# A change to a kernel

A Trainium2 kernel in raw Bass. Each change is traced through the code before it is run; then its result is given, and at the end why.

## The inputs

From the reference program:

~~~python
D_MODEL = 1024
BATCH = 1
SEQ = 512
DEPTH = 2
N_MIXERS = 2
HEAD_DIM = 64
SWA_Q_HEADS = D_MODEL // HEAD_DIM
SWA_KV_HEADS = SWA_Q_HEADS // 4
SWA_GROUP = SWA_Q_HEADS // SWA_KV_HEADS
SWA_WINDOW = 128
FOX_HEADS = D_MODEL // HEAD_DIM
BLOCK = 128
ROPE_THETA = 500000.0
ROT_DIM = HEAD_DIM // 4
N_EXPERTS = 16
N_GROUPS = 4
EXPERTS_PER_GROUP = N_EXPERTS // N_GROUPS
TOP_K = 2
D_EXPERT = D_MODEL // 4
ALPHA = (2.0 * DEPTH) ** 0.25
BETA = (8.0 * DEPTH) ** -0.25
LN_EPS = 1e-5
NEG = -1e30
N_SWA_LAYERS = (DEPTH + 1) // 2
N_FOX_LAYERS = DEPTH // 2
SWA_IN = (SWA_Q_HEADS + 2 * SWA_KV_HEADS) * HEAD_DIM
FOX_IN = 3 * FOX_HEADS * HEAD_DIM + FOX_HEADS
kernel_name = "hybrid_swa_sink_fox_deepnorm_group_moe"
_drawn_inputs = setup_inputs
def setup_inputs(seed: int = 0) -> dict:
    key = jax.random.key(seed)
    ks = jax.random.split(key, 20)
    f32 = jnp.float32
    nrm = lambda k, shape, s: jax.random.normal(k, shape, f32) * s
    qk_cols_swa = (SWA_Q_HEADS + SWA_KV_HEADS) * HEAD_DIM
    v_cols_swa = SWA_KV_HEADS * HEAD_DIM
    swa_w_in = jnp.concatenate([
        nrm(ks[1], (N_SWA_LAYERS, D_MODEL, qk_cols_swa), D_MODEL ** -0.5),
        nrm(ks[2], (N_SWA_LAYERS, D_MODEL, v_cols_swa), D_MODEL ** -0.5 * BETA)], axis=-1)
    fox_hd = FOX_HEADS * HEAD_DIM
    fox_w_in = jnp.concatenate([
        nrm(ks[5], (N_FOX_LAYERS, D_MODEL, 2 * fox_hd), D_MODEL ** -0.5),
        nrm(ks[6], (N_FOX_LAYERS, D_MODEL, fox_hd), D_MODEL ** -0.5 * BETA),
        nrm(ks[7], (N_FOX_LAYERS, D_MODEL, FOX_HEADS), 0.5 * D_MODEL ** -0.5)], axis=-1)
    return {
        "x": jax.random.normal(ks[0], (BATCH, SEQ, D_MODEL), f32),
        "ln_gain": 1.0 + nrm(ks[3], (DEPTH, 2, D_MODEL), 0.02),
        "ln_bias": nrm(ks[4], (DEPTH, 2, D_MODEL), 0.02),
        "swa_w_in": swa_w_in,
        "swa_sinks": nrm(ks[8], (N_SWA_LAYERS, SWA_Q_HEADS), 0.5),
        "swa_w_o": nrm(ks[9], (N_SWA_LAYERS, SWA_Q_HEADS * HEAD_DIM, D_MODEL), (SWA_Q_HEADS * HEAD_DIM) ** -0.5 * BETA),
        "fox_w_in": fox_w_in,
        "fox_b_f": jax.random.uniform(ks[10], (N_FOX_LAYERS, FOX_HEADS), f32, 1.0, 6.0),
        "fox_w_o": nrm(ks[11], (N_FOX_LAYERS, fox_hd, D_MODEL), fox_hd ** -0.5 * BETA),
        "w_router": nrm(ks[12], (D_MODEL, N_EXPERTS), D_MODEL ** -0.5),
        "b_router": nrm(ks[13], (N_EXPERTS,), 0.01),
        "w_gate": nrm(ks[14], (DEPTH, N_EXPERTS, D_MODEL, D_EXPERT), D_MODEL ** -0.5),
        "w_up": nrm(ks[15], (DEPTH, N_EXPERTS, D_MODEL, D_EXPERT), D_MODEL ** -0.5),
        "w_down": nrm(ks[16], (DEPTH, N_EXPERTS, D_EXPERT, D_MODEL), D_EXPERT ** -0.5 * BETA),
    }
def setup_inputs(seed=0):
    import zlib
    import numpy as np
    out = dict(_drawn_inputs(seed))
    spreads = {}
    factors = {'swa_sinks': 7.719}
    for name, (base, spread) in spreads.items():
        noise = np.random.default_rng([zlib.crc32(name.encode()), seed]).standard_normal(out[name].shape)
        drawn = base * np.exp(spread * noise) if base else spread * noise
        out[name] = __import__('jax').numpy.asarray(drawn.astype(out[name].dtype))
    for name, factor in factors.items():
        out[name] = (out[name] * factor).astype(out[name].dtype)
    return out
~~~

## The kernel

This version passes the check below. Parts that the changes do not touch are left out, as marked.

~~~python
import concourse.bass as bass
from concourse import mybir
from contextlib import ExitStack
P = 128
SEQ, D = 512, 1024
HD = 64
NH = D // HD
NKV = NH // 4
WINDOW = 128
NT = SEQ // P
KC = D // P
BLK = 512
NE, NG, TOPK = 16, 4, 2
EPG = NE // NG
F = D // 4
# ... lines 16 to 18 left out
ALPHA = (2.0 * DEPTH) ** 0.25
# ... lines 20 to 22 left out
CAP = 96
OVF = (SEQ * TOPK - 1) // CAP
SLOTS = (NE + OVF) * CAP
# ... lines 26 to 28 left out
RING = 4
SLOT_WORDS = KC * BLK + FC * D
IN_BLOCKS = (3, 6)
OUT_BLOCKS = 2
IN_USE = (0, IN_BLOCKS[0] + OUT_BLOCKS + NE)
OUT_USE = tuple(IN_USE[l] + IN_BLOCKS[l] for l in range(DEPTH))
IN_ORDER = ((2, 0, 1), (4, 5, 0, 1, 2, 3))
EXP_USE = tuple(OUT_USE[l] + OUT_BLOCKS for l in range(DEPTH))
# ... lines 37 to 42 stand in the diff
    ctx = ExitStack()
    with ctx:
        def sb(name, shape, dt=fp32):
            return ctx.enter_context(nc.sbuf_tensor(name, shape, dt))
        base = -(-nc.sbuf_base // 32) * 32
        xres = sb("xres", [P, NT, D])
        xT = sb("xT", [P, KC, SEQ])
        ring = sb("ring", [P, RING, SLOT_WORDS])
        lnp = sb("lnp", [P, 2, D])
        ident = sb("ident", [P, P])
        before_b = sb("before_b", [P, P], bf16)
        ones_b = sb("ones_b", [P, P], bf16)
        asn_b = sb("asn_b", [P, NT * NE], bf16)
        band = sb("band", [P, 2, P])
        causal_b = sb("causal_b", [P, P], bf16)
        ident_b = sb("ident_b", [P, P], bf16)
        cs = sb("cs", [P, NT, 2, ROT])
        sink = sb("sink", [P, NH])
        wr = sb("wr", [P, KC, NE])
        wf = sb("wf", [P, KC, NH])
        br = sb("br", [P, NE])
        bf = sb("bf", [NH, 1])
        stats = sb("stats", [P, NT, 2, 6])
        mv = sb("mv", [P, NT, 2])
        veps = sb("veps", [P, NT])
        rstd = sb("rstd", [P, NT])
        mhalf = sb("mhalf", [P, NT])
        nmax = sb("nmax", [P, 2, NT, 2])
        rsum = sb("rsum", [P, 2, NT, 2])
        esink = sb("esink", [P, 2, NT, 2])
# ... lines 73 to 78 stand in the diff
        def area(at, n, pattern=None, **kw):
            a = arena[:, at:at + n]
            return a.rearrange(pattern, **kw) if pattern else a
        QT = area(0, PAIRS * SEQ, "p (h t) -> p h t", h=PAIRS)
        KT = area(4096, PAIRS * SEQ, "p (h t) -> p h t", h=PAIRS)
        V = area(8192, NT * D, "p (t n) -> p t n", t=NT)
        sp = area(12288, 4 * SEQ, "p (b n) -> p b n", b=4)
        pT = area(14336, 2 * SEQ, "p (b n) -> p b n", b=2)
        heads_out = area(15360, 2 * SEQ, "p (b n) -> p b n", b=2)
        rtmp = area(16384, 2 * 8 * ROT, "p (a n) -> p a n", a=2)
        tok = area(6144, 2 * BLK, "p (b n) -> p b n", b=2)
        V0 = area(7168, NT * F, "p (t n) -> p t n", t=NT)
        zeros = lnp[:, 0, :]
        ones, before = area(14352, P), area(14352 + P, P)
        cb = lnp[:, :, :].rearrange("p b (h n) -> p b h n", h=2)
        fz = area(4096, 4 * SEQ, "p (k n) -> p k n", k=4)
        def small(at, *shape):
            n = 1
            for s in shape:
                n *= s
            a = area(at, n)
            if len(shape) == 2:
                return a.rearrange("p (a b) -> p a b", a=shape[0])
            if len(shape) == 3:
# ... lines 103 to 108 stand in the diff
        red = small(14640, 10, NT)
# ... lines 110 to 117 stand in the diff
        jo = sb("jo", [P, OVF])
        places = sb("places", [P, CAP])
        xe = area(0, 4 * D, "p (b n) -> p b n", b=4)
        xeT = area(4096, 2 * KC * CAP, "p (b c n) -> p b c n", b=2, c=KC)
        ssb = area(6144, 2 * F, "p (b n) -> p b n", b=2)
        hsb = area(6656, 2 * F, "p (b n) -> p b n", b=2)
        hT = area(7168, 2 * FC * CAP, "p (b c n) -> p b c n", b=2, c=FC)
        ysb = area(7680, 2 * D, "p (b n) -> p b n", b=2)
        gy = area(0, 4 * D, "p (b k n) -> p b k n", b=2, k=2)
        xT_at = base + 4 * NT * D
        ring_at = xT_at + 4 * KC * SEQ
        attn_high = nc.alloc_sbuf_tensor_at("attn_high", [P, KC, SEQ], fp32r, offset=xT_at)
        attn_low = nc.alloc_sbuf_tensor_at("attn_low", [P, KC, SEQ], fp32r, offset=arena_at)
        def behind_block(name, slot, shape):
            return nc.alloc_sbuf_tensor_at(name, shape, fp32r, offset=ring_at + 4 * (slot * SLOT_WORDS + KC * BLK))
# ... lines 133 to 138 stand in the diff
        def split(use, pair, c):
# ... lines 140 to 145 stand in the diff
        xs_t = xs.rearrange("(e p) d -> e p d", p=CAP)
        ys_t = ys.rearrange("(e p) d -> e p d", p=CAP)
        sems = {}
        def S(name):
            if name not in sems:
                sems[name] = ctx.enter_context(nc.semaphore(name))
            return sems[name]
        def chain(eng, name):
            n = [0]
            def link(ins):
                n[0] += 1
                ins.then_inc(S(name), 1)
                eng.wait_ge(S(name), n[0])
            return link
        def slot_in(k):
            return ring[:, k % RING, 0:KC * BLK].rearrange("p (c n) -> p c n", c=KC)
        def slot_down(k):
            return ring[:, k % RING, KC * BLK:SLOT_WORDS].rearrange("p (c n) -> p c n", c=FC)
        def weights_here(eng, k, more=0):
            eng.wait_ge(S(f"w_loaded{k % RING}"), ring_count(k) + more)
        def n_dmas(k):
            return 3 if any(EXP_USE[l] <= k < EXP_USE[l] + NE for l in range(DEPTH)) else 1
        def ring_count(k):
            return 16 * sum(n_dmas(j) for j in range(k % RING, k + 1, RING))
# ... lines 170 to 176 left out
        def _(eng):
            def load_x(t):
                eng.dma_start(xres[:, t, :], x[0, t * P:(t + 1) * P, :]).then_inc(S(f"x_in{t}"), 16)
# ... lines 180 to 189 left out
            def load_block(k, src):
                if k >= RING:
                    wait_used(k - RING)
                eng.dma_start(slot_in(k), src.rearrange("(c p) n -> p c n", p=P)).then_inc(S(f"w_loaded{k % RING}"), 16)
# ... lines 194 to 202 left out
            for l, (w_in, w_o) in enumerate(((swa_w_in[0], swa_w_o[0]), (fox_w_in[0], fox_w_o[0]))):
                for j in range(IN_BLOCKS[l]):
# ... lines 205 to 209 left out
                    if l == 0 and j == 0:
# ... lines 211 to 216 left out
                        eng.dma_start(wf[:, :, :], fox_w_in[0][:, 3 * D:3 * D + NH].rearrange("(c p) n -> p c n", p=P)).then_inc(S("const_in"), 16)
# ... lines 218 to 221 left out
                for u in range(OUT_BLOCKS):
                    k = EXP_USE[l] + u
                    wait_used(k - RING)
# ... lines 225 to 231 left out
                with eng.Fori(1, NE // RING) as i:
                    for u in range(RING):
                        k = EXP_USE[l] + u
                        eng.wait_ge(S(f"y_done{l}"), RING * i + u - (RING - 1))
                        load_expert(k, l, RING * i + u, S(f"w_loaded{k % RING}"))
                eng.wait_ge(S(f"routed{l}"), 1)
                n_ovf = eng.value_load(ovf_id[0:1, OVF:OVF + 1], min_val=0, max_val=OVF)
                k = EXP_USE[l] + NE
                with eng.If(n_ovf > 0):
                    wait_used(k - RING)
                    with eng.Fori(0, OVF) as j:
                        e = eng.value_load(ovf_id[0:1, bass.ds(j, 1)], min_val=0, max_val=NE - 1)
                        eng.wait_ge(S(f"ov_turn{l}"), OV_STEPS * (j + 1))
                        load_expert(k, l, e, S(f"ov_in{l}"))
                        eng.dma_start(xe[0:CAP, 0, :], xs_t[j + NE]).then_inc(S(f"ov_in{l}"), 16)
                        eng.wait_ge(S(f"ov_turn{l}"), OV_STEPS * (j + 1) + 11)
                        eng.dma_start(ys_t[j + NE], ysb[0:CAP, 0, :]).then_inc(S(f"ov_stored{l}"), 16)
            for t in range(NT):
                eng.wait_ge(S(f"x_ready{l}1"), t + 1)
                eng.dma_start(out[0, t * P:(t + 1) * P, :], xres[:, t, :]).then_inc(S("out_done"), 16)
            eng.wait_ge(S("out_done"), 16 * NT)
        @block.gpsimd
        def _(eng):
            link = chain(eng, "pool_step")
            link(eng.memset(ident[:, :], 0.0))
            eng.affine_select(out=ident[:, :], in_=ident[:, :], compare_op=ALU.not_equal, fill=1.0,
                              base=0, pattern=[[-1, P]], channel_multiplier=1).then_inc(S("ident"), 1)
            eng.wait_ge(S("ident"), 1)
            link(eng.memset(ones, 1.0))
            link(eng.affine_select(out=before, in_=ones, compare_op=ALU.is_ge, fill=0.0,
                                   base=-1, pattern=[[1, P]], channel_multiplier=-1))
            link(eng.memset(band[:, :, :], 0.0))
            link(eng.affine_select(out=band[:, 0, :], in_=band[:, 0, :], compare_op=ALU.is_ge, fill=NEG / SCALE,
                                   base=-1, pattern=[[1, P]], channel_multiplier=-1))
            link(eng.affine_select(out=band[:, 1, :], in_=band[:, 1, :], compare_op=ALU.is_ge, fill=NEG / SCALE,
                                   base=0, pattern=[[-1, P]], channel_multiplier=1))
            link(eng.iota(w4[:, :], [[-1, NG]], base=NG, channel_multiplier=0, allow_small_or_imprecise_dtypes=True))
            link(eng.iota(w16[:, :], [[-1, NE]], base=NE, channel_multiplier=0, allow_small_or_imprecise_dtypes=True))
            link(eng.iota(e_cap[:, :], [[CAP, NE]], base=0, channel_multiplier=0, allow_small_or_imprecise_dtypes=True))
            link(eng.iota(jo[:, :], [[1, OVF]], base=0, channel_multiplier=0, allow_small_or_imprecise_dtypes=True))
            link(eng.iota(places[:, :], [[1, CAP]], base=0, channel_multiplier=0, allow_small_or_imprecise_dtypes=True))
            link(eng.memset(mhalf[:, :], -0.5))
            link(eng.tensor_copy(before_b[:, :], before))
# ... lines 275 to 288 stand in the diff
            def norm_rstd(l, w, gather=None):
                for t in range(NT):
                    eng.wait_ge(S(f"ln_stats{l}{w}"), t + 1)
                    link(eng.tensor_scalar(veps[:, t:t + 1], mv[:, t, 1:2], LN_EPS, None, ALU.add))
# ... lines 293 to 295 left out
                if w == 0:
                    eng.wait_ge(S(f"x_ready{l}{w}"), NT)
# ... lines 298 to 301 left out
            for l in range(DEPTH):
# ... lines 303 to 314 left out
                    if l == 1 and hp + 2 < PAIRS:
                        eng.wait_ge(S("sp_ready"), 2 * STEPS * l + 2 * NT * (hp + 1))
                        load_bias(hp + 2)
                if l == 1:
# ... lines 319 to 333 stand in the diff
                def gather(t):
                    if t >= 2:
                        eng.wait_ge(S(f"mixed{l}"), t - 1)
                    for k in range(TOPK):
                        eng.indirect_dma_start(gy[:, t % 2, k, :], None, ys,
                                               bass.IndirectOffsetOnAxis(ap=pos[:, t, k:k + 1], axis=0)).then_inc(S(f"gy_in{l}{t % 2}"), 16)
# ... lines 340 to 343 left out
        def _(eng):
            def turn_x(t, a):
                if a == "in":
                    eng.wait_ge(S(f"x_in{t}"), 16)
                else:
                    eng.wait_ge(S(f"x_ready{a}"), t + 1)
# ... lines 350 to 352 left out
                for c in range(KC):
                    mm = eng.transpose(bank[3 + c // 4][:, (c % 4) * P:(c % 4 + 1) * P],
                                       xres[:, t, c * P:(c + 1) * P], ident[:, :])
                mm.then_inc(S(f"xt_done{a}"), 1)
            eng.wait_ge(S("ident"), 1)
            turn_x(0, "in")
            for l in range(DEPTH):
# ... lines 360 to 366 left out
                if l == 0:
                    def turn_heads(k):
# ... lines 369 to 371 left out
                        for i in range(4):
                            mm = eng.transpose(bank[5 + k % 2][:, i * P:(i + 1) * P], tok[:, k % 2, i * P:(i + 1) * P], ident[:, :])
                        mm.then_inc(S("qkT_done"), 1)
                    for j in range(IN_BLOCKS[0]):
                        for t in range(NT):
# ... lines 377 to 380 left out
                            for c in range(KC):
# ... lines 382 to 387 left out
                                mm = three(bank[k % 2][:, :], x0_high[:, c, cols], xlow[:, c, cols], wh, wl, c)
                            mm.then_inc(S(f"proj_done{l}"), 1)
                            if k >= 1:
                                turn_heads(k - 1)
                else:
                    turn_x(0, "01")
                    for t in range(NT):
                        xT_here("01", t)
                        cols = slice(t * P, (t + 1) * P)
                        for b in range(2):
# ... lines 398 to 404 left out
                            for c in range(KC):
                                _, wh, wl = split(IN_USE[1] + b, b, c)
                                mm = three(bank[b][:, :], x1_high[:, c, cols], xlow[:, c, cols], wh, wl, c)
                            mm.then_inc(S(f"proj_done{l}"), 1)
# ... lines 409 to 411 left out
                    for c in range(KC):
                        mm = three(bank[7][0:NH, :], wf_parts[:, 0, c, :], wf_parts[:, 1, c, :], x1_high[:, c, :], xlow[:, c, :], c)
                    mm.then_inc(S("forget"), 1)
                    for g in range(4 * 4):
# ... lines 416 to 419 left out
                        for c in range(KC):
                            xh, xl = x1_high[:, c, :], xlow[:, c, :]
                            wh, wl = wsplit[g % 2][:, 0, c, :], wsplit[g % 2][:, 1, c, :]
                            mm = three(bank[k % 2][:, :], wh, wl, xh, xl, c)
                        mm.then_inc(S(f"proj_done{l}"), 1)
# ... lines 425 to 428 left out
                def scores(s):
                    hp, n = STEP[s]
                    k0, k1 = keys(n)
# ... lines 432 to 439 left out
                    for half in range(2):
                        r = slice(HD * half, HD * half + HD)
                        kp = 2 * hp // (NH // NKV) if l == 0 else hp
                        mm = eng.matmul(s_bank(s, half)[:, 0:nk], QT[r, hp, n * P:(n + 1) * P], KT[r, kp, k0 * P:k1 * P],
                                        start=True, stop=(l == 0))
                        if l == 0:
                            mm.then_inc(S("s_done"), 1)
# ... lines 447 to 450 left out
                def turn_probs(s):
                    hp, n = STEP[s]
                    k0, k1 = keys(n)
                    for half in range(2):
# ... lines 455 to 457 left out
                        for i in range(k1 - k0):
                            mm = eng.transpose(bank[3 + half][:, i * P:(i + 1) * P],
                                               sp[:, 2 * (s % 2) + half, i * P:(i + 1) * P], ident[:, :])
                        mm.then_inc(S("pT_done"), 1)
                def mix(s):
                    hp, n = STEP[s]
                    k0, k1 = keys(n)
# ... lines 465 to 469 left out
                    for half in range(2):
# ... lines 471 to 473 left out
                        for i in range(k1 - k0):
                            mm = eng.matmul(bank[5 + hp % 2][:, at:at + HD], pT[:, half, i * P:(i + 1) * P],
                                            (V0 if l == 0 else V)[:, k0 + i, v:v + HD], start=(i == 0), stop=(i == k1 - k0 - 1))
                        mm.then_inc(S("pv_done"), 1)
                def turn_out(hp):
                    eng.wait_ge(S("o_ready"), PAIRS * l + hp + 1)
                    for n in range(NT):
                        mm = eng.transpose(bank[5 + hp % 2][:, n * P:(n + 1) * P], heads_out[:, hp % 2, n * P:(n + 1) * P], ident[:, :])
                    mm.then_inc(S("oT_done"), 1)
                if l == 0:
                    eng.wait_ge(S("consts"), 1)
# ... lines 485 to 498 left out
                def route(t):
# ... lines 500 to 502 left out
                    for c in range(KC):
                        mm = eng.matmul(bank[7][:, t * NE:(t + 1) * NE], xT[:, c, t * P:(t + 1) * P], wr[:, c, :],
                                        start=(c == 0), stop=(c == KC - 1))
                    mm.then_inc(S(f"logits{l}"), 1)
                for t in range(NT):
                    for b in range(OUT_BLOCKS):
# ... lines 509 to 513 left out
                        for c in range(KC):
# ... lines 515 to 518 left out
                            mm = three(bank[b][:, :], ah, al, wh, wl, c)
                        mm.then_inc(S(f"wo_done{l}"), 1)
                        if t >= 1 and b == 0:
                            turn_x(t - 1, f"{l}0")
                    if t >= 1:
                        route(t - 1)
                turn_x(NT - 1, f"{l}0")
                route(NT - 1)
# ... lines 527 to 532 stand in the diff
                    return mm
                def gate_up(b, use):
                    w = slot_in(use)
                    for c in range(KC):
                        mm = eng.matmul(bank[2 + b][0:CAP, :], xeT[:, b, c, :], w[:, c, :], start=(c == 0), stop=(c == KC - 1))
                    return mm
                def turn_h(b):
                    for c in range(FC):
                        mm = eng.transpose(bank[4][:, c * P:c * P + CAP], hsb[0:CAP, b, c * P:(c + 1) * P], ident[0:CAP, 0:CAP])
                    return mm
                def down(b, use):
                    w = slot_down(use)
                    for half in range(2):
                        for c in range(FC):
                            mm = eng.matmul(bank[5 + half][0:CAP, :], hT[:, b, c, :], w[:, c, half * BLK:(half + 1) * BLK],
                                            start=(c == 0), stop=(c == FC - 1))
                    return mm
                def step(i, u, first=False, last=False):
# ... lines 551 to 553 left out
                    eng.wait_ge(S(f"xeT_dve{l}"), e + 1)
                    eng.wait_ge(S(f"w_loaded{use % RING}"), 48 * i + ring_count(use))
                    gate_up(u % 2, use).then_inc(S(f"gu_done{l}"), 1)
                    if not first:
# ... lines 558 to 564 stand in the diff
                def down_of(e, b, use, reused):
                    eng.wait_ge(S(f"hT_ready{l}"), e + 1)
                    if reused:
# ... lines 568 to 580 stand in the diff
                with eng.Fori(0, NE // 4 - 1) as i:
                    for u in range(2, 6):
                        step(i, u)
                for u in range(2, 4):
# ... lines 585 to 588 left out
                n_ovf = eng.value_load(ovf_id[0:1, OVF:OVF + 1], min_val=0, max_val=OVF)
                with eng.If(n_ovf > 0):
                    eng.wait_ge(S(f"y_act{l}"), NE)
                    eng.wait_ge(S(f"y_dve{l}"), NE)
                    with eng.Fori(0, OVF) as j:
# ... lines 594 to 602 left out
        def _(eng):
            def evac_x(a, t):
                eng.wait_ge(S(f"xt_done{a}"), t + 1)
                eng.copy(xT[:, 0:4, t * P:(t + 1) * P], bank[3][:, :].rearrange("p (c n) -> p c n", c=4)).then_inc(S(f"xt_act{a}"), 1)
            def high_weights(g):
# ... lines 608 to 610 left out
                eng.copy(wsplit[g % 2][:, 0, :, :], slot_in(use)[:, :, (g % 4) * P:(g % 4 + 1) * P]).then_inc(S("w_high"), 1)
            def in_weights_high(p):
# ... lines 613 to 617 left out
                eng.copy(high, w).then_inc(S("in_high"), 1)
            def x_high(t):
                eng.wait_ge(S("xt_donein"), t + 1)
                for half in range(2):
                    ins = eng.copy(x0_high[:, 4 * half:4 * half + 4, t * P:(t + 1) * P],
                                   bank[3 + half][:, :].rearrange("p (c n) -> p c n", c=4))
                ins.then_inc(S("xt_actin"), 1)
# ... lines 625 to 627 left out
            for l in range(DEPTH):
# ... lines 629 to 647 left out
                else:
# ... lines 649 to 652 left out
                    for g in range(4 * 4):
# ... lines 654 to 656 left out
                        if g % 2 == 0:
# ... lines 658 to 660 left out
                            eng.copy(dst, bank[0][:, :]).then_inc(S("proj_free10"), 1)
# ... lines 662 to 675 left out
                def evac_probs(s):
# ... lines 677 to 681 left out
                    eng.copy(pT[:, 0, 0:nk], bank[3][:, 0:nk]).then_inc(S("pT_ready0"), 1)
                def out_weights_high(p):
                    w, high, _ = split(OUT_USE[l] + p // KC, p // KC, p % KC)
                    weights_here(eng, OUT_USE[l] + p // KC)
                    eng.copy(high, w).then_inc(S(f"out_high{l}"), 1)
                def out_high_part(hp):
                    eng.wait_ge(S("oT_done"), PAIRS * l + hp + 1)
                    eng.copy(attn_high[:, hp, :], bank[5 + hp % 2][:, :]).then_inc(S("aT_high"), 1)
                expo(0, 0)
                expo(0, 1)
                for s in range(STEPS):
# ... lines 693 to 698 left out
                        expo_sinks(s // NT)
                    if s % 2 == 1:
                        out_weights_high(s // 2)
                    if s >= NT and s % NT == 2:
# ... lines 703 to 713 stand in the diff
                    eng.dma_start(ys_t[e], ysb[0:CAP, b, :]).then_inc(S(f"y_stored{l}{b}"), 16)
                def evac_rows(e, b):
                    eng.wait_ge(S(f"xeT_done{l}"), e + 1)
                    eng.copy(xeT[:, b, 0:4, :], bank[0][:, :].rearrange("p (c n) -> p c n", c=4)[:, :, 0:CAP]).then_inc(S(f"xeT_act{l}"), 1)
# ... lines 718 to 720 left out
                def evac_y(e, b, stored):
                    eng.wait_ge(S(f"y_done{l}"), e + 1)
                    if stored is not None:
                        eng.wait_ge(S(f"y_stored{l}{b}"), stored)
                    eng.copy(ysb[0:CAP, b, 0:BLK], bank[5][0:CAP, :]).then_inc(S(f"y_act{l}"), 1)
                def step(i, u, first=False, last=False):
                    e = 4 * i + u
# ... lines 728 to 749 stand in the diff
                    for u in range(3, 7):
                        step(i, u)
                for u in range(3, 8):
                    step(NE // 4 - 2, u, last=(u == 7))
                evac_y(NE - 1, 1, 16 * ((NE - 1) // 2))
                store_rows(NE - 1, 1)
                n_ovf = eng.value_load(ovf_id[0:1, OVF:OVF + 1], min_val=0, max_val=OVF)
                with eng.If(n_ovf > 0):
                    eng.wait_ge(S(f"y_stored{l}0"), 16 * NE // 2)
                    with eng.Fori(0, OVF) as j:
                        eng.wait_ge(S(f"ov_turn{l}"), OV_STEPS * (j + 1) + 1)
                        eng.copy(xeT[:, 0, 0:4, :], bank[0][:, :].rearrange("p (c n) -> p c n", c=4)[:, :, 0:CAP]).then_inc(S(f"ov_turn{l}"), 1)
# ... lines 762 to 764 left out
                        eng.copy(ysb[0:CAP, 0, 0:BLK], bank[5][0:CAP, :]).then_inc(S(f"ov_turn{l}"), 1)
                def state_high(t):
                    eng.wait_ge(S(f"xt_done{l}1"), t + 1)
                    for half in range(2):
                        ins = eng.copy(x1_high[:, 4 * half:4 * half + 4, t * P:(t + 1) * P],
                                       bank[3 + half][:, :].rearrange("p (c n) -> p c n", c=4))
                    ins.then_inc(S(f"xt_act{l}1"), 1)
                if l + 1 < DEPTH:
                    for p in range(2 * KC):
                        w, high, _ = split(IN_USE[1] + p // KC, p // KC, p % KC)
                        weights_here(eng, IN_USE[1] + p // KC)
                        eng.copy(high, w).then_inc(S("v_high"), 1)
                    eng.copy(wf_parts[:, 0, :, :], wf[:, :, :]).then_inc(S("v_high"), 1)
                    state_high(0)
                    for t in range(NT):
                        for b in range(2):
                            eng.wait_ge(S("proj_done1"), 2 * t + b + 1)
                            eng.copy(V[:, t, b * BLK:(b + 1) * BLK], bank[b][:, :]).then_inc(S(f"proj_free1{b}"), 1)
# ... lines 783 to 788 left out
        def _(eng):
# ... lines 790 to 804 left out
            def norm(l, w, t):
# ... lines 806 to 816 left out
                eng.scalar_tensor_tensor(v, v, rstd[:, t:t + 1], lnp[:, 1, :], ALU.mult, ALU.add).then_inc(S(f"x_ready{l}{w}"), 1)
# ... lines 818 to 821 left out
            def x_low(t):
                eng.wait_ge(S("xt_actin"), t + 1)
                for half in range(2):
                    cols = slice(t * P, (t + 1) * P)
                    ins = eng.tensor_tensor(xlow[:, 4 * half:4 * half + 4, cols], bank[3 + half][:, :].rearrange("p (c n) -> p c n", c=4),
                                            x0_high[:, 4 * half:4 * half + 4, cols], ALU.subtract)
                ins.then_inc(S("xt_dvein"), 1)
# ... lines 829 to 833 left out
            for l in range(DEPTH):
                if l == 0:
# ... lines 836 to 842 left out
                    for k in range(GROUPS[0]):
# ... lines 844 to 861 left out
                        if IN_ORDER[0][j] < 2:
                            eng.tensor_tensor(hv[:, :, h:ROT], tc[:, :, h:ROT], ts[:, :, 0:h], ALU.add).then_inc(S("roped"), 1)
# ... lines 864 to 871 left out
                else:
# ... lines 873 to 884 left out
                    eng.tensor_scalar(c, c, -1.0 / SCALE, None, ALU.mult).then_inc(S("decay"), 1)
# ... lines 886 to 930 left out
                def normalise(hp):
                    eng.wait_ge(S("exp_done"), 2 * STEPS * l + 2 * NT * (hp + 1))
                    rs = rsum[:, hp % 2, :, :]
                    if l == 0:
                        eng.wait_ge(S("sink_exp"), hp + 1)
                        link(eng.tensor_tensor(esink[:, hp % 2, :, :], esink[:, hp % 2, :, :], rs, ALU.add))
                        rs = esink[:, hp % 2, :, :]
# ... lines 938 to 942 left out
                    eng.tensor_tensor(heads_out[:, hp % 2, :].rearrange("p (n h d) -> p n h d", n=NT, h=2),
                                      bank[5 + hp % 2][:, :].rearrange("p (n h d) -> p n h d", n=NT, h=2),
                                      ri.unsqueeze(3).to_broadcast([P, NT, 2, HD]), ALU.mult).then_inc(S("o_ready"), 1)
# ... lines 946 to 949 left out
                if l == 0:
                    eng.wait_ge(S("consts"), 1)
# ... lines 952 to 969 left out
                for t in range(NT):
                    for b in range(OUT_BLOCKS):
                        eng.wait_ge(S(f"wo_done{l}"), OUT_BLOCKS * t + b + 1)
                        v = xres[:, t, b * BLK:(b + 1) * BLK]
                        ins = eng.scalar_tensor_tensor(v, v, ALPHA, bank[b][:, :], ALU.mult, ALU.add)
                        ins.then_inc(S(f"res_done{l}"), 1)
# ... lines 976 to 978 left out
                        link(half_stats(t, b))
                    norm(l, 0, t)
                evac_x_tile(f"{l}0", NT - 1)
                def over(a, n):
# ... lines 983 to 989 stand in the diff
                link(eng.tensor_reduce(mx, lg, X, ALU.max))
                eng.tensor_tensor(lg, lg, over(mx, NE), ALU.subtract).then_inc(S("shifted"), 1)
                eng.wait_ge(S("expd"), l + 1)
                link(eng.tensor_reduce(sm, pr, X, ALU.add))
                link(eng.reciprocal(rs, sm))
                link(eng.tensor_tensor(pr, pr, over(rs, NE), ALU.mult))
                eng.tensor_tensor(pair[:, :, :, 0:3], prg[:, :, :, 0:3], prg[:, :, :, 1:4], ALU.add)
                eng.tensor_tensor(pair[:, :, :, 3:5], prg[:, :, :, 0:2], prg[:, :, :, 2:4], ALU.add)
                link(eng.tensor_tensor(pair[:, :, :, 5:6], prg[:, :, :, 0:1], prg[:, :, :, 3:4], ALU.add))
                link(eng.tensor_reduce(gs, pair, X, ALU.max))
                link(eng.tensor_reduce(gm, gs, X, ALU.max))
                link(eng.tensor_tensor(gk, gs, over(gm, NG), ALU.is_equal))
                link(eng.tensor_tensor(gk, gk, tiles(w4[:, :]), ALU.mult))
                link(eng.tensor_reduce(kb, gk, X, ALU.max))
                link(eng.tensor_tensor(gk, gk, over(kb, NG), ALU.is_equal))
                link(eng.tensor_scalar(gs, gk, -1.0, None, ALU.add))
                mskg = msk.rearrange("p t (g e) -> p t g e", g=NG)
                link(eng.tensor_tensor(mskg, prg, gk.unsqueeze(3).to_broadcast([P, NT, NG, EPG]), ALU.mult))
                link(eng.tensor_tensor(mskg, mskg, gs.unsqueeze(3).to_broadcast([P, NT, NG, EPG]), ALU.add))
                for v, kk, oh in ((v1, k1, oh1), (v2, k2, oh2)):
                    link(eng.tensor_reduce(v, msk, X, ALU.max))
                    link(eng.tensor_tensor(tmp, msk, over(v, NE), ALU.is_equal))
                    link(eng.tensor_tensor(tmp, tmp, tiles(w16[:, :]), ALU.mult))
                    link(eng.tensor_reduce(kk, tmp, X, ALU.max))
                    link(eng.tensor_tensor(oh, tmp, over(kk, NE), ALU.is_equal))
                    if oh is oh1:
# ... lines 1016 to 1022 stand in the diff
                link(eng.tensor_tensor(gates[:, :, 1], v2, rs, ALU.mult))
                eng.wait_ge(S("ranked"), l + 1)
                eng.tensor_copy(tmp, bank[2][:, 0:NT * NE].rearrange("p (t e) -> p t e", t=NT))
                link(eng.tensor_copy(tot, bank[6][:, 0:NT * NE].rearrange("p (t e) -> p t e", t=NT)))
# ... lines 1027 to 1035 stand in the diff
                    link(eng.scalar_tensor_tensor(ext, cnt, float(m * CAP), ext, ALU.is_gt, ALU.add))
                link(eng.memset(dlt, 0.0))
                link(eng.tensor_tensor_scan(inc, ext, dlt, 0.0, ALU.add, ALU.add))
                link(eng.tensor_tensor(dlt, inc, ext, ALU.subtract))
                link(eng.tensor_scalar(dlt, dlt, float(CAP), float(CAP * (NE - 1)), ALU.mult, ALU.add))
                link(eng.tensor_tensor(dlt, dlt, e_cap[:, :], ALU.subtract))
                link(eng.tensor_scalar(slot, tmp, float(CAP), None, ALU.is_ge))
                link(eng.tensor_tensor(slot, slot, tiles(dlt), ALU.mult))
                link(eng.tensor_tensor(slot, slot, tmp, ALU.add))
                link(eng.tensor_tensor(slot, slot, tiles(e_cap[:, :]), ALU.add))
                link(eng.tensor_tensor(oh1, oh1, slot, ALU.mult))
                link(eng.tensor_tensor(oh2, oh2, slot, ALU.mult))
                link(eng.tensor_reduce(posf[:, :, 0], oh1, X, ALU.add))
                link(eng.tensor_reduce(posf[:, :, 1], oh2, X, ALU.add))
                eng.tensor_copy(pos[:, :, :], posf).then_inc(S("placed"), 1)
                row = cmpo[0:1]
                link(eng.tensor_tensor(row, inc[0:1].unsqueeze(1).to_broadcast([1, OVF, NE]),
                                       jo[0:1, :].unsqueeze(2).to_broadcast([1, OVF, NE]), ALU.is_le))
                link(eng.tensor_reduce(ids[0:1, 0:OVF], row, X, ALU.add))
                link(eng.tensor_scalar(ids[0:1, 0:OVF], ids[0:1, 0:OVF], float(NE - 1), None, ALU.min))
                link(eng.tensor_copy(ids[0:1, OVF:OVF + 1], inc[0:1, NE - 1:NE]))
                eng.tensor_copy(ovf_id[0:1, :], ids[0:1, :]).then_inc(S(f"routed{l}"), 1)
                eng.wait_ge(S(f"routed{l}"), 1)
                def evac_rows(e, b):
                    eng.wait_ge(S(f"xeT_done{l}"), e + 1)
# ... lines 1061 to 1064 left out
                def times_up(e, b):
                    eng.wait_ge(S(f"silu{l}"), e + 1)
                    eng.tensor_tensor(hsb[0:CAP, b, :], ssb[0:CAP, b, :], bank[2 + b][0:CAP, F:2 * F], ALU.mult).then_inc(S(f"h_ready{l}"), 1)
                def evac_y(e, b, stored):
# ... lines 1069 to 1071 left out
                    eng.tensor_copy(ysb[0:CAP, b, BLK:D], bank[6][0:CAP, :]).then_inc(S(f"y_dve{l}"), 1)
                def step(i, u, first=False, last=False):
                    e = 4 * i + u
                    if not first:
                        evac_hT(e - 1, (u - 1) % 2)
                    times_up(e, u % 2)
                    if not last:
                        evac_rows(e + 1, (u + 1) % 2)
# ... lines 1080 to 1087 stand in the diff
                with eng.Fori(0, NE // 4 - 1) as i:
                    for u in range(3, 7):
                        step(i, u)
                step(NE // 4 - 1, 3, last=True)
                evac_hT(NE - 1, 1)
                evac_y(NE - 1, 1, 16 * ((NE - 1) // 2))
                n_ovf = eng.value_load(ovf_id[0:1, OVF:OVF + 1], min_val=0, max_val=OVF)
                with eng.If(n_ovf > 0):
                    eng.wait_ge(S(f"y_stored{l}0"), 16 * NE // 2)
                    with eng.Fori(0, OVF) as j:
# ... lines 1098 to 1100 left out
                        eng.tensor_tensor(hsb[0:CAP, 0, :], ssb[0:CAP, 0, :], bank[2][0:CAP, F:2 * F], ALU.mult).then_inc(S(f"ov_turn{l}"), 1)
# ... lines 1102 to 1104 left out
                        eng.tensor_copy(ysb[0:CAP, 0, BLK:D], bank[6][0:CAP, :]).then_inc(S(f"ov_turn{l}"), 1)
# ... lines 1106 to 1110 left out
                def state_low(t):
                    eng.wait_ge(S(f"xt_act{l}1"), t + 1)
                    for half in range(2):
                        cols = slice(t * P, (t + 1) * P)
                        ins = eng.tensor_tensor(xlow[:, 4 * half:4 * half + 4, cols], bank[3 + half][:, :].rearrange("p (c n) -> p c n", c=4),
                                                x1_high[:, 4 * half:4 * half + 4, cols], ALU.subtract)
                    ins.then_inc(S(f"xt_dve{l}1"), 1)
                if l + 1 < DEPTH:
                    value_weights_low(0, KC)
                for t in range(NT):
# ... lines 1121 to 1123 left out
                    v = xres[:, t, :]
                    link(eng.scalar_tensor_tensor(v, gy[:, t % 2, 0, :], gates[:, t, 0:1], v, ALU.mult, ALU.add))
                    if l + 1 < DEPTH and t >= 2:
                        state_low(t - 1)
                    eng.scalar_tensor_tensor(v, gy[:, t % 2, 1, :], gates[:, t, 1:2], v, ALU.mult, ALU.add).then_inc(S(f"mixed{l}"), 1)
# ... lines 1129 to 1144 left out
    half = ROT // 2
# ... lines 1146 to 1160 left out
~~~

## The check

Each version is built for the chip and then run in the instruction-level simulator with its race detector on. The run must end, and the outputs must be finite and agree with the reference within bounds. A version can fail by a data race, a semaphore race, a deadlock, NaN or inf, wrong values, a read of memory that it has not written, or a refusal by the build. The simulator fills memory that was never written with NaN and refuses most reads of bytes that still belong to an earlier tile.

## Change 1, to the kernel above

~~~diff
--- before.py
+++ after.py
@@ -37,6 +37,7 @@
 def trunk(nc, x, ln_gain, ln_bias, swa_w_in, swa_sinks, swa_w_o, fox_w_in, fox_b_f, fox_w_o,
           w_router, b_router, w_gate, w_up, w_down, rope, out):
     fp32, fp32r, bf16, i32, u32 = mybir.dt.float32, mybir.dt.float32r, mybir.dt.bfloat16, mybir.dt.int32, mybir.dt.uint32
+    fp16 = mybir.dt.float16
     ALU = mybir.AluOpType
     ACT = mybir.ActivationFunctionType
     X = mybir.AxisListType.X
@@ -73,6 +74,8 @@
         rinv = sb("rinv", [P, 2, NT, 2])
         gates = sb("gates", [P, NT, 2])
         pos = sb("pos", [P, NT, 2], u32)
+        row_ids = sb("row_ids", [CAP, NE], u32)
+        tok_id = sb("tok_id", [P, NT])
         ovf_id = sb("ovf_id", [1, OVF + 1], i32)
         arena_at = -(-nc.sbuf_base // 32) * 32
         arena = sb("arena", [P, 12288 + KC * SEQ + 2 * KC * NH])
@@ -103,6 +106,8 @@
                 return a.rearrange("p (a b c) -> p a b c", a=shape[0], b=shape[1])
             return a
         lg, pr, tmp, msk, oh1, oh2, tot, slot = (small(14000 + 64 * k, NT, NE) for k in range(8))
+        oh12 = area(14256, 128).rearrange("p (k t e) -> p k t e", k=2, t=NT)
+        lp12 = area(14000, 128).rearrange("p (k t e) -> p k t e", k=2, t=NT)
         prg = area(14064, 64).rearrange("p (t g e) -> p t g e", t=NT, g=NG)
         pair = small(14512, NT, NG, 6)
         gs, gk = small(14608, NT, NG), small(14624, NT, NG)
@@ -110,8 +115,8 @@
         ids = small(14684, OVF + 1)
         ext, inc, dlt = (small(14704 + 16 * k, NE) for k in range(3))
         posf = small(14800, NT, 2)
+        rank = small(14808, 2, NT)
         cmpo = small(14840, OVF, NE)
-        picks = area(9728, NT * CAP, "p (t n) -> p t n", t=NT)
         w4 = sb("w4", [P, NG])
         w16 = sb("w16", [P, NE])
         e_cap = sb("e_cap", [P, NE])
@@ -133,6 +138,8 @@
         xlow = nc.alloc_sbuf_tensor_at("xlow", [P, KC, SEQ], fp32r, offset=xT_at)
         x1_high = nc.alloc_sbuf_tensor_at("x1_high", [P, KC, SEQ], fp32r, offset=arena_at + 4 * 12288)
         wf_parts = nc.alloc_sbuf_tensor_at("wf_parts", [P, 2, KC, NH], fp32r, offset=arena_at + 4 * (12288 + KC * SEQ))
+        place_is = nc.alloc_sbuf_tensor_at("place_is", [P, 2, NT, CAP], fp16, offset=arena_at + 4 * 9728)
+        id_part = nc.alloc_sbuf_tensor_at("id_part", [P, 2, NT, NE], fp16, offset=arena_at + 4 * 10112)
         x0_high = nc.alloc_sbuf_tensor_at("x0_high", [P, KC, SEQ], fp32r, offset=arena_at + 4 * 8192)
         halves = [behind_block(f"high{i}", i, [P, KC // 2, BLK]) for i in range(RING)]
         lows = [nc.alloc_sbuf_tensor_at(f"low{i}", [P, KC, BLK], fp32r, offset=ring_at + 4 * i * SLOT_WORDS) for i in range(RING)]
@@ -140,6 +147,7 @@
             return slot_in(use)[:, c, :], halves[2 * pair + c // 4][:, c % 4, :], lows[use % RING][:, c, :]
         wsplit = [behind_block(f"wsplit{i}", i, [P, 2, KC, P]) for i in range(2)]
         bank = [ctx.enter_context(nc.psum_tensor(f"bank{i}", [P, 512], fp32)) for i in range(8)]
+        xd = nc.dram_tensor("xd", [SEQ, D], fp32).ap()
         xs = nc.dram_tensor("xs", [SLOTS, D], fp32).ap()
         ys = nc.dram_tensor("ys", [SLOTS, D], fp32).ap()
         cd = nc.dram_tensor("cd", [NH, SEQ], fp32).ap()
@@ -275,14 +283,13 @@
             link(eng.tensor_copy(ones_b[:, :], ones))
             link(eng.tensor_copy(ident_b[:, :], ident[:, :]))
             link(eng.tensor_copy(causal_b[:, :], band[:, 1, :]))
+            link(eng.iota(tok_id[:, :], [[P, NT]], base=0, channel_multiplier=1, allow_small_or_imprecise_dtypes=True))
             eng.memset(zeros, 0.0).then_inc(S("consts"), 1)
             eng.wait_ge(S("consts"), 1)
-            eng.wait_ge(S(f"w_loaded{2}"), 16)
-            eng.dma_start(xs.rearrange("(e p) d -> p e d", p=CAP),
-                          zeros[0:CAP].unsqueeze(1).to_broadcast([CAP, NE + OVF, D])).then_inc(S("cleared"), 16)
+            eng.wait_ge(S("w_loaded2"), 16)
             eng.dma_start(ys.rearrange("(e p) d -> p e d", p=CAP)[:, NE:NE + OVF, :],
                           zeros[0:CAP].unsqueeze(1).to_broadcast([CAP, OVF, D])).then_inc(S("cleared"), 16)
-            eng.wait_ge(S("cleared"), 32)
+            eng.wait_ge(S("cleared"), 16)
             def load_norm(l, w):
                 eng.dma_start(lnp[:, 0, :], ln_gain[l, w].partition_broadcast(P)).then_inc(S("ln_in"), 16)
                 eng.dma_start(lnp[:, 1, :], ln_bias[l, w].partition_broadcast(P)).then_inc(S("ln_in"), 16)
@@ -319,15 +326,31 @@
                     eng.wait_ge(S("sp_ready"), 2 * STEPS * l + 2 * STEPS)
                     load_norm(1, 0)
                 norm_rstd(l, 0)
+                eng.wait_ge(S("x_stored"), 16 * NT * (l + 1))
+                eng.wait_ge(S("ids_ready"), l + 1)
+                for e in range(NE):
+                    if e >= RING:
+                        eng.wait_ge(S(f"xeT_done{l}"), e - RING + 1)
+                    eng.indirect_dma_start(xe[0:CAP, e % RING, :], None, xd,
+                                           bass.IndirectOffsetOnAxis(ap=row_ids[:, e:e + 1], axis=0)).then_inc(S(f"xe_in{l}{e % RING}"), 16)
                 eng.wait_ge(S("placed"), l + 1)
-                for t in range(NT):
-                    for k in range(TOPK):
-                        eng.indirect_dma_start(xs, bass.IndirectOffsetOnAxis(ap=pos[:, t, k:k + 1], axis=0),
-                                               xres[:, t, :], None).then_inc(S(f"scattered{l}"), 16)
                 for b in range(2):
                     eng.wait_ge(S(f"y_stored{l}{b}"), 16 * NE // 2)
                 n_ovf = eng.value_load(ovf_id[0:1, OVF:OVF + 1], min_val=0, max_val=OVF)
                 with eng.If(n_ovf > 0):
+                    over = S(f"ov_placed{l}")
+                    eng.memset(xe[:, 1, :], 0.0).then_inc(over, 16)
+                    eng.wait_ge(over, 16)
+                    eng.dma_start(xs.rearrange("(e p) d -> p e d", p=CAP)[:, NE:NE + OVF, :],
+                                  xe[0:CAP, 1, :].unsqueeze(1).to_broadcast([CAP, OVF, D])).then_inc(over, 16)
+                    eng.wait_ge(over, 32)
+                    for t in range(NT):
+                        eng.dma_start(xe[:, 0, :], xd[t * P:(t + 1) * P, :]).then_inc(over, 16)
+                        eng.wait_ge(over, 32 + 48 * t + 16)
+                        for k in range(TOPK):
+                            eng.indirect_dma_start(xs, bass.IndirectOffsetOnAxis(ap=pos[:, t, k:k + 1], axis=0),
+                                                   xe[:, 0, :], None).then_inc(over, 16)
+                        eng.wait_ge(over, 32 + 48 * (t + 1))
                     eng.sem_inc(S(f"ov_turn{l}"), OV_STEPS)
                     with eng.Fori(0, OVF) as j:
                         eng.wait_ge(S(f"ov_stored{l}"), 16 * j + 16)
@@ -527,6 +550,12 @@
                 eng.wait_ge(S("assigned"), l + 1)
                 eng.matmul(bank[2][:, 0:NT * NE], before_b[:, :], asn_b[:, :], start=True, stop=True)
                 eng.matmul(bank[6][:, 0:NT * NE], ones_b[:, :], asn_b[:, :], start=True, stop=True).then_inc(S("ranked"), 1)
+                eng.wait_ge(S("places_ready"), l + 1)
+                for k in range(TOPK):
+                    for t in range(NT):
+                        mm = eng.matmul(bank[5][0:CAP, 0:NE], place_is[:, k, t, :], id_part[:, k, t, :],
+                                        start=(k + t == 0), stop=(k + t == TOPK + NT - 2))
+                mm.then_inc(S("ids_done"), 1)
                 def turn_rows(b):
                     for c in range(KC):
                         mm = eng.transpose(bank[c // 4][:, (c % 4) * P:(c % 4) * P + CAP], xe[0:CAP, b, c * P:(c + 1) * P], ident[0:CAP, 0:CAP])
@@ -558,7 +587,7 @@
                         eng.wait_ge(S(f"h_ready{l}"), e)
                         turn_h((u - 1) % 2).then_inc(S(f"hT_done{l}"), 1)
                     if not last:
-                        eng.wait_ge(S(f"xe_in{l}{(u + 1) % 4}"), 16 * i + 16 * ((u + 1) // 4) + (16 if (u + 1) % 4 else 0))
+                        eng.wait_ge(S(f"xe_in{l}{(u + 1) % 4}"), 16 * i + 16 * ((u + 1) // 4) + 16)
                         turn_rows((u + 1) % 4).then_inc(S(f"xeT_done{l}"), 1)
                     if not first:
                         down_of(e - 1, (u - 1) % 2, use - 1, u > 1 or not isinstance(i, int) or i > 0)
@@ -568,13 +597,7 @@
                         eng.wait_ge(S(f"y_act{l}"), e)
                         eng.wait_ge(S(f"y_dve{l}"), e)
                     down(b, use).then_inc(S(f"y_done{l}"), 1)
-                eng.wait_ge(S("picks_ready"), l + 1)
-                for half in range(2):
-                    for t in range(NT):
-                        mm = eng.matmul(bank[half][0:CAP, :], picks[:, t, :], xres[:, t, half * BLK:(half + 1) * BLK],
-                                        start=(t == 0), stop=(t == NT - 1))
-                    mm.then_inc(S(f"picked{l}"), 1)
-                eng.wait_ge(S(f"xe0_ready{l}"), 2)
+                eng.wait_ge(S(f"xe_in{l}0"), 16)
                 turn_rows(0).then_inc(S(f"xeT_done{l}"), 1)
                 step(0, 0, first=True)
                 step(0, 1)
@@ -703,11 +726,11 @@
                         out_high_part(s // NT - 1)
                 out_high_part(PAIRS - 1)
                 for t in range(NT):
+                    eng.wait_ge(S(f"x_ready{l}0"), t + 1)
+                    eng.dma_start(xd[t * P:(t + 1) * P, :], xres[:, t, :]).then_inc(S("x_stored"), 16)
                     evac_x(f"{l}0", t)
                 eng.wait_ge(S("shifted"), l + 1)
                 eng.activation(pr, lg, ACT.Exp).then_inc(S("expd"), 1)
-                def load_rows(e, b):
-                    eng.dma_start(xe[0:CAP, b, :], xs_t[e]).then_inc(S(f"xe_in{l}{b}"), 16)
                 def store_rows(e, b):
                     eng.wait_ge(S(f"y_dve{l}"), e + 1)
                     eng.wait_ge(S(f"y_act{l}"), e + 1)
@@ -728,22 +751,14 @@
                     silu(e, u % 2)
                     if not last:
                         evac_rows(e + 1, (u + 1) % 2)
-                        if not isinstance(i, int) or e + 5 < NE:
-                            load_rows(e + 5, (u + 1) % 4)
                     if not first:
                         started = not isinstance(i, int) or 4 * i + u - 1 >= 2
                         evac_y(e - 1, (u - 1) % 2, 32 * i + 16 * ((u - 1) // 2) if started else None)
                         store_rows(e - 1, (u - 1) % 2)
-                eng.wait_ge(S(f"picked{l}"), 1)
-                eng.copy(xe[0:CAP, 0, 0:BLK], bank[0][0:CAP, :]).then_inc(S(f"xe0_ready{l}"), 1)
                 evac_rows(0, 0)
-                eng.wait_ge(S(f"scattered{l}"), 16 * NT * TOPK)
-                for b in range(1, 4):
-                    load_rows(b, b)
-                load_rows(4, 0)
                 for u in range(3):
                     step(0, u, first=(u == 0))
-                eng.wait_ge(S(f"picked{l}"), 2)
+                eng.wait_ge(S("x_stored"), 16 * NT * (l + 1))
                 for t in range(NT):
                     eng.activation(xres[:, t, :], xres[:, t, :], ACT.Copy, scale=ALPHA).then_inc(S(f"scaled{l}"), 1)
                 with eng.Fori(0, NE // 4 - 2) as i:
@@ -983,7 +998,7 @@
                     return a.unsqueeze(2).to_broadcast([P, a.shape[1], n])
                 def tiles(a):
                     return a.unsqueeze(1).to_broadcast([P, NT, a.shape[1]])
-                mx, sm, rs, gm, kb, v1, k1, v2, k2, asn0 = (red[:, k, :] for k in range(10))
+                mx, sm, rs, gm, kb, v1, k1, v2, k2 = (red[:, k, :] for k in range(9))
                 eng.wait_ge(S(f"logits{l}"), NT)
                 lps = bank[7][:, 0:NT * NE].rearrange("p (t e) -> p t e", t=NT)
                 link(eng.tensor_tensor(lg, lps, tiles(br[:, :]), ALU.add))
@@ -1016,7 +1031,9 @@
                         link(eng.tensor_scalar(tmp, oh1, -4.0, None, ALU.mult))
                         link(eng.tensor_tensor(msk, msk, tmp, ALU.add))
                 eng.tensor_tensor(asn_b[:, :], oh1.rearrange("p t e -> p (t e)"), oh2.rearrange("p t e -> p (t e)"), ALU.add).then_inc(S("assigned"), 1)
-                eng.tensor_tensor(asn0, oh1[:, :, 0], oh2[:, :, 0], ALU.add)
+                if l == 0:
+                    eng.wait_ge(S("consts"), 1)
+                eng.tensor_tensor(id_part[:, :, :, :], oh12, tok_id[:, :].unsqueeze(1).unsqueeze(3).to_broadcast([P, 2, NT, NE]), ALU.mult)
                 link(eng.tensor_tensor(sm, v1, v2, ALU.add))
                 link(eng.reciprocal(rs, sm))
                 eng.tensor_tensor(gates[:, :, 0], v1, rs, ALU.mult)
@@ -1027,9 +1044,12 @@
                 for t in range(1, NT):
                     link(eng.tensor_tensor(tot[:, t, :], tot[:, t, :], tot[:, t - 1, :], ALU.add))
                 link(eng.tensor_tensor(tmp[:, 1:NT, :], tmp[:, 1:NT, :], tot[:, 0:NT - 1, :], ALU.add))
-                for t in range(NT):
-                    ins = eng.tensor_scalar(picks[:, t, :], places[:, :], tmp[:, t, 0:1], asn0[:, t:t + 1], ALU.is_equal, ALU.mult)
-                ins.then_inc(S("picks_ready"), 1)
+                link(eng.tensor_tensor(lp12, oh12, tmp.unsqueeze(1).to_broadcast([P, 2, NT, NE]), ALU.mult))
+                link(eng.tensor_reduce(rank[:, :, :], lp12, X, ALU.add))
+                eng.tensor_tensor(place_is[:, :, :, :], places[:, :].unsqueeze(1).unsqueeze(1).to_broadcast([P, 2, NT, CAP]),
+                                  rank[:, :, :].unsqueeze(3).to_broadcast([P, 2, NT, CAP]), ALU.is_equal).then_inc(S("places_ready"), 1)
+                eng.wait_ge(S("ids_done"), l + 1)
+                eng.tensor_copy(row_ids[:, :], bank[5][0:CAP, 0:NE]).then_inc(S("ids_ready"), 1)
                 cnt = tot[:, NT - 1, :]
                 link(eng.tensor_scalar(ext, cnt, float(CAP), None, ALU.is_gt))
                 for m in range(2, (SEQ - 1) // CAP + 1):
@@ -1080,8 +1100,6 @@
                     if not first:
                         started = not isinstance(i, int) or 4 * i + u - 1 >= 2
                         evac_y(e - 1, (u - 1) % 2, 32 * i + 16 * ((u - 1) // 2) if started else None)
-                eng.wait_ge(S(f"picked{l}"), 2)
-                eng.tensor_copy(xe[0:CAP, 0, BLK:D], bank[1][0:CAP, :]).then_inc(S(f"xe0_ready{l}"), 1)
                 evac_rows(0, 0)
                 for u in range(3):
                     step(0, u, first=(u == 0))
~~~

### Trace

1. Hunks in order.
 - `fp16` name added.
 - `row_ids` [96,16] u32 and `tok_id` [128,4] added to SBUF.
 - Views `oh12` (14256..14384), `lp12` (14000..14128) and `rank` (14808..14816) added; `picks` removed.
 - `place_is` and `id_part`, fp16, at arena words 9728 and 10112.
 - DRAM `xd` added.
 - Pool: `iota` for `tok_id`; `xs` clearing removed; `cleared` wait 16.
 - Pool: sixteen gathers `xd` to `xe`, with the scatter moved into the overflow `If`.
 - PE: eight matmuls into `bank[5]`; the picks matmuls go; `xe_in` wait formula changed.
 - Scalar: stores `xres` to `xd`; loses `load_rows`, the `picked` and `scattered` waits and its `xe` copy.
 - Vector: `id_part`, `lp12`, `rank`, `place_is`, `row_ids` added; `asn0`, picks and its `xe` copy removed.

2. Space. CAP=96, OVF=1023//96=10, SLOT_WORDS=4096+2048=6144. Large tensors: ring 98304, `xres` 16384, `xT` 16384, `lnp` 8192, arena 16640*4=66560, total 205824 bytes. The smaller tensors, taking ROT as 16, come to about 5640, including the new 64+16. The sum is about 211464, plus some 200 bytes of rounding, against 208 KiB = 212992. It fits, unless the unseen base is large; growth is only 80 bytes.

3. Do the new views overlap live data? `small(14000+64*k)` gives lg 14000, pr 14064, tmp 14128, msk 14192, oh1 14256, oh2 14320. So `oh12` is exactly oh1 and oh2, and `lp12` is lg and pr. Both are dead then: Exp was closed by `expd`, and pr's last reader builds `mskg`. tmp starts at 14128, where `lp12` ends. posf ends at 14808, `rank` at 14816, and cmpo starts at 14840. `place_is` is 768 fp16 = 384 words, ending at 10112; `id_part` is 64 words, ending at 10176. `ysb` ends at 9728. `V` and `x0_high` cover those words, but PE reads them before the logits, on which Vector waited. Scalar's `V` for layer 1 comes after the experts. No live overlap.

4. Operands. `place_is[:, k, t, :]` is K=128, M=96; `id_part` is N=16; both are fp16, output fp32 in one bank. The Vector patterns have three free dims, like `pair`. `tok_id` is 128t+p, at most 511, exact in fp16. It is written by a linked iota before `consts`, for which Vector waits at l==0. `places` precedes the same increment.

5. Do the ids come out right? For k=0, t=0 `start` holds once. `stop` needs k+t=4, so only k=1, t=3. tmp holds the exclusive rank after its linked cross-tile add, so `rank` is the rank in the chosen expert. Rank 95 matches column 95; rank 96 matches none and remains overflow. Each (place, expert) gets at most one nonzero id. An empty place gets id 0, so it gathers token 0: finite, and its y row is named by no `pos`. A token's two experts differ because msk is lowered by 4 at oh1.

6. Vector same-engine hazards. `oh12` comes from linked writes. `lp12` and `rank` are linked. `id_part` is unlinked, but it precedes several completed links and the `places_ready` increment. Later `oh1 *= slot` touches neither fp16 tensor. The handover of the fp16 tensors to PE is closed by `then_inc(S("places_ready"), 1)` and PE's `wait_ge(S("places_ready"), l + 1)`.

7. Bank 5: does another engine touch it? The last attention readers are behind `wo_done` and `assigned`. Vector waits `ids_done` >= l+1, then copies to `row_ids`. The next PE write of bank 5 is `down` for expert 0, behind `hT_ready`, which Vector raises later. Bank 2 was read before `places_ready`, so `gate_up` is clear. Banks 0 and 1 in `turn_rows(0)` lost the picks use, and their `wo` data were read before `assigned`.

8. Gather ring. e=0..3 go at once. e=4 waits `xeT_done` >= 1, so slot 0 is read out; e=9 waits 6 (expert 5, slot 1); e=15 waits 12 (expert 11, slot 3). PE: expert 0 waits `xe_in0` 16. At i=0, u=0 it waits `xe_in1` for 16. At i=0, u=3 it waits `xe_in0` for 0+16+16=32, expert 4. At i=2, u=5, the next expert is 14: slot 2, 32+16+16=64, its fourth gather. At i=3, u=2, expert 15 wants slot 3 at 48+0+16=64. All agree. Consecutive increments of one semaphore are separated by PE's wait and `xeT_done`, so no shared-flight ambiguity exists.

9. Could Pool stall the rest? While it waits for `xeT_done`, the experts need weights from sync, `silu` from Scalar and Vector's copies; none waits for Pool's later `pos` gathers. `ids_ready` precedes `routed` on Vector without depending on Pool's later gathers. No cycle.

10. `xd` store. Scalar waits `x_ready{l}0` >= t+1, issues the DMA, then `evac_x`. For t=1 that wait needs norm of tile 1, which needs both `wo` matmuls; PE's `turn_x(0)` sits between them and needs banks 3 and 4 only. `evac_x` of tile 0 precedes the t=1 wait. At t=3 it is the same. `x_stored` is waited only at totals 64 and 128, by Pool before gathers and by Scalar before scaling `xres`. That closes the read of `xres` against the write. In layer 1 the stores follow all layer-0 gathers through PE and Vector.

11. Index lifetime. Pool waits `ids_ready` before it uses `row_ids`. Layer 1 rewrites it after layer 0's gathers were consumed. `xe` shares words with `QT` and `gy`; layer-1 `gy` writes follow the `y_stored` waits.

12. Overflow. `over` runs 16 (memset), 32 (zero store), then per t: load to 48+48t, scatters to 80+48t. Waits: t=0 48, 80; t=3 192, 224. Slot 1 is free since both `y_stored` waits passed. The uninitialised `xs` expert rows are no longer read: sync reads `xs_t[j + NE]` only, zeroed before the scatter. `ov_turn` is raised after the last wait. Slot 0 is then handed to sync.

13. `eng.memset(...).then_inc(over, 16)` mixes a compute increment with DMA increments. The Trainium skill's DMA rules say to dedicate a DMA semaphore and have it 0 at first DMA use. Here it is 16. Every wait follows in one sequence, so arithmetic holds; a checker might object, and the printed lines do not settle that.

14. Removed waits. `scattered`, `picked`, `xe0_ready` and `picks_ready` lose both sides in the diff. `cleared` has one DMA and waits 16; unseen waits for 32 would matter, but none is printed.

15. Weighing: no certain fault. The riskiest new access is the gather from `xd` into reused `xe` slots, closed by the `x_stored`, `ids_ready` and `xeT_done` waits. Residual doubt is the mixed `over` semaphore and tight space. The forecast is a pass.

Verdict before the run: it passes the check (chance of passing: 80 in 100).

### Result

The version passed the check.

## Why change 1 passed

A near version was refused by the build:

~~~text
AssertionError: ran out of SBUF while allocating tensor w4 (dt.float32[128, 4]); need 16B, have 0B (base=229344, top=229344)
  line 1170, in kernel: trunk(nc, *args)
  line 121, in trunk: w4 = sb("w4", [P, NG])
  line 47, in sb: return ctx.enter_context(nc.sbuf_tensor(name, shape, dt))
~~~

From that version to this one:

~~~diff
--- before.py
+++ after.py
@@ -77,7 +77,4 @@
         row_ids = sb("row_ids", [CAP, NE], u32)
         tok_id = sb("tok_id", [P, NT])
-        id_part = sb("id_part", [P, 2, NT, NE], fp16)
-        place_is = sb("place_is", [P, 2, NT, CAP], fp16)
-        rank = sb("rank", [P, 2, NT])
         ovf_id = sb("ovf_id", [1, OVF + 1], i32)
         arena_at = -(-nc.sbuf_base // 32) * 32
@@ -95,4 +92,5 @@
         tok = area(6144, 2 * BLK, "p (b n) -> p b n", b=2)
         V0 = area(7168, NT * F, "p (t n) -> p t n", t=NT)
+        zeros = lnp[:, 0, :]
         ones, before = area(14352, P), area(14352 + P, P)
         cb = lnp[:, :, :].rearrange("p b (h n) -> p b h n", h=2)
@@ -118,4 +116,5 @@
         ext, inc, dlt = (small(14704 + 16 * k, NE) for k in range(3))
         posf = small(14800, NT, 2)
+        rank = small(14808, 2, NT)
         cmpo = small(14840, OVF, NE)
         w4 = sb("w4", [P, NG])
@@ -140,4 +139,6 @@
         x1_high = nc.alloc_sbuf_tensor_at("x1_high", [P, KC, SEQ], fp32r, offset=arena_at + 4 * 12288)
         wf_parts = nc.alloc_sbuf_tensor_at("wf_parts", [P, 2, KC, NH], fp32r, offset=arena_at + 4 * (12288 + KC * SEQ))
+        place_is = nc.alloc_sbuf_tensor_at("place_is", [P, 2, NT, CAP], fp16, offset=arena_at + 4 * 9728)
+        id_part = nc.alloc_sbuf_tensor_at("id_part", [P, 2, NT, NE], fp16, offset=arena_at + 4 * 10112)
         x0_high = nc.alloc_sbuf_tensor_at("x0_high", [P, KC, SEQ], fp32r, offset=arena_at + 4 * 8192)
         halves = [behind_block(f"high{i}", i, [P, KC // 2, BLK]) for i in range(RING)]
@@ -283,6 +284,11 @@
             link(eng.tensor_copy(ident_b[:, :], ident[:, :]))
             link(eng.tensor_copy(causal_b[:, :], band[:, 1, :]))
-            eng.iota(tok_id[:, :], [[P, NT]], base=0, channel_multiplier=1, allow_small_or_imprecise_dtypes=True).then_inc(S("consts"), 1)
+            link(eng.iota(tok_id[:, :], [[P, NT]], base=0, channel_multiplier=1, allow_small_or_imprecise_dtypes=True))
+            eng.memset(zeros, 0.0).then_inc(S("consts"), 1)
             eng.wait_ge(S("consts"), 1)
+            eng.wait_ge(S("w_loaded2"), 16)
+            eng.dma_start(ys.rearrange("(e p) d -> p e d", p=CAP)[:, NE:NE + OVF, :],
+                          zeros[0:CAP].unsqueeze(1).to_broadcast([CAP, OVF, D])).then_inc(S("cleared"), 16)
+            eng.wait_ge(S("cleared"), 16)
             def load_norm(l, w):
                 eng.dma_start(lnp[:, 0, :], ln_gain[l, w].partition_broadcast(P)).then_inc(S("ln_in"), 16)
~~~

The result turns on SBUF space. The near version declared `id_part`, `place_is` and `rank` with `sb(...)`: 256 + 1536 + 32 = 1824 bytes per partition. The allocator then reached `base=229344, top=229344`, and `w4`, which needs 16 bytes, was refused.

This version puts the same data in words the arena already owns: `offset=arena_at + 4 * 9728`, `offset=arena_at + 4 * 10112` and `rank = small(14808, 2, NT)`. At `w4` the allocator therefore stands at 227520. What follows (`w4`, `w16`, `e_cap`, `jo`, `places`) is 568 bytes, or 608 if each is padded to 32, so at least 1216 bytes stay free. The limit comes from the message; the SBUF page's 224 KiB is 229376, which is 32 more.

The reuse must also not hit live data. `ysb` ends at word 9728. `place_is` takes 384 words to 10112 and `id_part` 64 words to 10176. `rank` starts where `posf` ends, 14808, and stops at 14816, before `cmpo` at 14840. `V` and `x0_high` cover the fp16 words, but their layer-0 and layer-1 readers finish before the logits that Vector awaits with `eng.wait_ge(S(f"logits{l}"), NT)`.

The near version never ran, so its message says nothing about ordering.

The trace in hindsight. Step 2 decided it, with step 3 for the overlays. Recounted: 205824 + 5640 = 211464; `xe_in` waits 16, 32, 64, 64; overflow counts 48, 80, 192, 224; `stop` only at k=1, t=3.

Step 2 took ROT as 16 and left the starting base open. The near message fits a start near 16 KiB and closes that doubt with at least 1216 bytes free. The last step named the `xd` gather as riskiest, while the near version's refusal shows space was the tighter place.

Step 13's mixed `over` semaphore brought no refusal when built; whether the overflow branch executed is not shown. Steps 10 and 14 touch left-out lines.

To carry over. When a change adds on-chip tensors to a nearly full SBUF, add up the bytes of every new allocation up to the last one declared; where a buffer is overlaid on an arena instead, check its word range against each neighbour and the last reader of those words.
